# A change to a kernel

A Trainium2 kernel in Tile for eight cores. Each change is traced through the code before it is run; then its result is given, and at the end why.

## The inputs

From the reference program:

~~~python
D_MODEL = 2048
BATCH = 1
SEQ = 1024
DEPTH = 1
ATT_HEADS = 8
ATT_QK_DIM = 64
ATT_V_DIM = 2 * ATT_QK_DIM
D_ATT = ATT_HEADS * ATT_V_DIM
D_ATT_QK = ATT_HEADS * 2 * ATT_QK_DIM
Q_BLOCK = 128
D_SSM = D_MODEL // 2
SSM_GROUP = 16
SSM_GROUPS = D_SSM // SSM_GROUP
SSM_STATE = 64
DT_MIN = 1e-3
DT_MAX = 1e-1
IN_SIZES = (D_ATT_QK, D_ATT_QK, D_ATT, D_ATT, D_SSM, D_SSM, D_MODEL, D_MODEL)
N_IN = sum(IN_SIZES)
RMS_EPS = 1e-6
kernel_name = "hybrid_diffattn_s5_gated_block"
~~~

The reference program's inputs, by name, type and shape, before any split over the cores:

~~~text
x: bfloat16 [1, 1024, 2048]
ln_gain: bfloat16 [1, 2048]
w_in: bfloat16 [1, 2048, 10240]
q_norm_gain: bfloat16 [1, 64]
k_norm_gain: bfloat16 [1, 64]
lambda_q1: bfloat16 [1, 64]
lambda_k1: bfloat16 [1, 64]
lambda_q2: bfloat16 [1, 64]
lambda_k2: bfloat16 [1, 64]
subln_gain: bfloat16 [1, 128]
ssm_lambda_re: bfloat16 [1, 64, 64]
ssm_lambda_im: bfloat16 [1, 64, 64]
ssm_log_dt: bfloat16 [1, 64]
ssm_b_re: bfloat16 [1, 64, 64, 16]
ssm_b_im: bfloat16 [1, 64, 64, 16]
ssm_c_re: bfloat16 [1, 64, 16, 64]
ssm_c_im: bfloat16 [1, 64, 16, 64]
ssm_d: bfloat16 [1, 1024]
w_glu: bfloat16 [1, 1024, 1024]
b_glu: bfloat16 [1, 1024]
w_proj_att: bfloat16 [1, 1024, 2048]
w_proj_ssm: bfloat16 [1, 1024, 2048]
w_out: bfloat16 [1, 2048, 2048]
~~~

## The kernel

This version passes the check below.

~~~python
import math
import concourse.bass as bass
import concourse.tile as tile
from concourse import mybir
from concourse.libnrt import PhysicalAddress, get_dma_mask_from_physical
from concourse.libnrt_rust import logical_to_physical_core_id
from concourse.masks import make_identity
F32 = mybir.dt.float32
BF = mybir.dt.bfloat16
H16 = mybir.dt.float16
AF = mybir.ActivationFunctionType
OP = mybir.AluOpType
AX = mybir.AxisListType
P = 128
GROUPS = [list(range(8))]
EPS = 1e-6
GLU_AT = 8
def input_shard_spec():
    E = ("core_a", "core_b", "hbm")
    return {
        "x": (None, E, None),
        "ssm_lambda_re": (None, E, None),
        "ssm_lambda_im": (None, E, None),
        "ssm_log_dt": (None, E),
        "ssm_b_re": (None, E, None, None),
        "ssm_b_im": (None, E, None, None),
        "ssm_c_re": (None, E, None, None),
        "ssm_c_im": (None, E, None, None),
        "ssm_d": (None, E),
        "w_glu": (None, None, E),
        "b_glu": (None, E),
        "w_proj_att": (None, None, E),
        "w_proj_ssm": (None, None, E),
    }
def kernel(tc, ins, outs):
    nc = tc.nc
    V, S, G, T, SY = nc.vector, nc.scalar, nc.gpsimd, nc.tensor, nc.sync
    x, w_in, w_out = ins["x"], ins["w_in"], ins["w_out"]
    out = outs[0]
    from contextlib import ExitStack
    es = ExitStack()
    with es:
        per = es.enter_context(tc.sbuf_pool(name="per", bufs=1))
        rot = es.enter_context(tc.sbuf_pool(name="rot", bufs=2))
        dram = es.enter_context(tc.tile_pool(name="dram", bufs=1, space=bass.MemoryType.DRAM))
        psum = es.enter_context(tc.psum_pool(name="psum", bufs=2))
        def mm_ps(shape, dt=F32):
            return psum.tile(shape, dt, name="mm", tag="mm")
        def tr_ps(shape, dt, i):
            return psum.tile(shape, dt, name="tr%d" % i, tag="tr%d" % i, bufs=1)
        def s_ps(shape, dt, i):
            return psum.tile(shape, dt, name="s%d" % i, tag="s%d" % i, bufs=1)
        wp = es.enter_context(tc.sbuf_pool(name="wp", bufs=1, side="right"))
        wuz = wp.tile([P, 2, 16, 128], BF, name="wuz", tag="wuz")
        wu, wz = wuz[:, 0], wuz[:, 1]
        wga = wp.tile([P, 16, 256], BF, name="wga", tag="wga")
        wq = wp.tile([P, 16, 512], BF, name="wq", tag="wq")
        wgs = wp.tile([P, 16, 256], BF, name="wgs", tag="wgs")
        xTs = [wp.tile([P, 8, 4, P], H16, name="xT%d" % i, tag="xT%d" % i) for i in range(4)]
        def xm(kt, h):
            return xTs[kt // 4][:, h * 4:(h + 1) * 4, kt % 4, :]
        def xb(kt, b):
            return xTs[kt // 4][:, b, kt % 4, :]
        def load_w(dst, base, width, col=0):
            src = w_in[0, :, bass.ds(pid * width + base, width)].rearrange("(k p) c -> p k c", p=P)
            return SY.dma_start(out=dst[:, :, col:col + width], in_=src)
        def load_wu(half):
            src = w_in[0, half * 1024:(half + 1) * 1024, bass.ds(pid * 128 + 4096, 128)]
            return SY.dma_start(out=wu[:, half * 8:half * 8 + 8, :], in_=src.rearrange("(k p) c -> p k c", p=P))
        def load_wga(q):
            src = w_in[0, q * 512:(q + 1) * 512, bass.ds(pid * 256 + 6144, 256)]
            return SY.dma_start(out=wga[:, q * 4:q * 4 + 4, :], in_=src.rearrange("(k p) c -> p k c", p=P))
        tmp_es = ExitStack()
        sp = tmp_es.enter_context(tc.sbuf_pool(name="sp", bufs=1))
        sp2 = sp
        own = per.tile([P, 4, 2048], BF, name="own", tag="g1")
        xo, sqj = own[:, 0, :], own[:, 3, :]
        ho = own[:, 1, :].bitcast(H16)
        hT = own[:, 2, :].bitcast(H16).rearrange("p (k t) -> p k t", t=P)
        man_es = ExitStack()
        man_es.enter_context(tc.manual_schedule(engines={
            mybir.EngineType.PE, mybir.EngineType.Pool, mybir.EngineType.Activation,
            mybir.EngineType.DVE, mybir.EngineType.SP}))
        for q in range(4):
            SY.dma_start(out=xo[:, q * 512:(q + 1) * 512], in_=x[0, :, q * 512:(q + 1) * 512])
        gain_b = sp.tile([16, P], BF, name="gain_b")
        SY.dma_start(out=gain_b[:], in_=ins["ln_gain"][0].rearrange("(k p) -> k p", p=P))
        pid = SY.partition_id()
        par = sp.tile([P, 2, 4], BF, name="par")
        ldt = sp.tile([P, 4], BF, name="ldt")
        ident = per.tile([P, P], F32, name="ident")
        id_h = per.tile([P, P], H16, name="id_h")
        id_b = per.tile([P, P], BF, name="id_b")
        mhalf = per.tile([P, 4], F32, name="mhalf")
        io9 = sp.tile([P, 9], F32, name="io9")
        io24 = sp.tile([P, 24], F32, name="io24")
        CP = sp.tile([P, 2, 4, 2, 144], BF, name="CP")
        WP = sp.tile([P, 2, 4, 2, 128], BF, name="WP")
        TP = sp.tile([P, 8, 128], BF, name="TP")
        mask = per.tile([P, P], BF, name="mask")
        bri = sp.tile([P, 2, 4, 16], BF, name="bri")
        cnat = sp.tile([P, 2, 2, 64], BF, name="cnat")
        dsk = sp.tile([16, 8, 16], BF, name="dsk")
        lam4 = sp.tile([P, 4, 64], BF, name="lam4")
        qkg_b = per.tile([P, 4], BF, name="qkg_b")
        wglu = per.tile([P, 8, 128], BF, name="wglu")
        load_wu(0)
        load_wga(0)
        def load_att_small():
          for i, n in enumerate(("q_norm_gain", "k_norm_gain")):
            for c in range(2):
                SY.dma_start(out=qkg_b[c * 64:(c + 1) * 64, i:i + 1], in_=ins[n][0].unsqueeze(1))
          SY.dma_start(out=qkg_b[:, 2:3], in_=ins["subln_gain"][0].unsqueeze(1))
          SY.dma_start(out=qkg_b[:, 3:4], in_=ins["b_glu"][0].unsqueeze(1))
          for i, n in enumerate(("lambda_q1", "lambda_k1", "lambda_q2", "lambda_k2")):
            SY.dma_start(out=lam4[:, i, :], in_=ins[n][0].partition_broadcast(P))
        V.memset(mhalf[:], -0.5)
        make_identity(nc, ident[:])
        G.tensor_copy(id_b[:], ident[:])
        G.tensor_copy(id_h[:], ident[:])
        G.iota(io9[:], [[1, 9]], base=0, channel_multiplier=0, allow_small_or_imprecise_dtypes=True)
        G.iota(io24[:, 0:16], [[8, 16]], base=0, channel_multiplier=0, allow_small_or_imprecise_dtypes=True)
        G.iota(io24[:, 16:24], [[1, 8]], base=1, channel_multiplier=0, allow_small_or_imprecise_dtypes=True)
        for i, n in enumerate(("ssm_lambda_re", "ssm_lambda_im")):
            G.dma_start(out=par[:, i, :], in_=ins[n][0].rearrange("(j g) p -> (g p) j", g=2))
        for g2 in range(2):
            G.dma_start(
                out=ldt[g2 * 64:(g2 + 1) * 64, :],
                in_=ins["ssm_log_dt"][0].rearrange("(j g) -> g j", g=2)[g2].partition_broadcast(64),
            )
        gain = per.tile([P, 16], F32, name="gain")
        ss4 = per.tile([P, 4], F32, name="ss4")
        rs1 = per.tile([P, 1], F32, name="rs1")
        u_bf = sp.tile([P, 8, 128], BF, name="u_bf", tag="uy")
        S.activation(rs1[:], mhalf[:, 0:1], AF.Sqrt, scale=-1.0)
        def qs(q):
            return slice(q * 512, (q + 1) * 512)
        for q in range(4):
            if q % 2:
                S.activation(sqj[:, qs(q)], xo[:, qs(q)], AF.Square, accum_out=ss4[:, q:q + 1])
            else:
                V.scalar_tensor_tensor(sqj[:, qs(q)], xo[:, qs(q)], 1.0, xo[:, qs(q)], OP.mult, OP.mult,
                                       accum_out=ss4[:, q:q + 1])
        gps = tr_ps([P, 16], BF, 0)
        T.transpose(gps[:], gain_b[:], id_b[0:16, 0:16])
        V.tensor_reduce(rs1[:], ss4[:], AX.X, OP.add)
        V.tensor_scalar(rs1[:], rs1[:], 1.0 / 2048, EPS, OP.mult, OP.add)
        V.reciprocal(rs1[:], rs1[:])
        S.activation(rs1[:], rs1[:], AF.Sqrt)
        V.tensor_copy(gain[:], gps[:])
        for q in range(4):
            if q % 2:
                S.activation(ho[:, qs(q)], xo[:, qs(q)], AF.Copy, scale=rs1[:, 0:1])
            else:
                V.tensor_scalar(ho[:, qs(q)], xo[:, qs(q)], rs1[:, 0:1], None, OP.mult)
        pcs = [(0, 1), (1, 2), (2, 4), (4, 8), (8, 12), (12, 16)]
        hps = [mm_ps([P, 1, P], H16), mm_ps([P, 1, P], H16), tr_ps([P, 2, P], H16, 1), tr_ps([P, 4, P], H16, 0),
               s_ps([P, 4, P], H16, 0), s_ps([P, 4, P], H16, 1)]
        with tc.collective(replica_groups=GROUPS, shared_outs=[t[:] for t in xTs], sems=6, stream="x") as cc:
            incs, trigs, evs = [], [], []
            def dst(q):
                k0, k1 = pcs[q]
                return xTs[k0 // 4][:, :, k0 % 4:k0 % 4 + k1 - k0, :].rearrange("p r k t -> p r (k t)")
            for q, (k0, k1) in enumerate(pcs):
                for kt in range(k0, k1):
                    T.transpose(hps[q][:, kt - k0, :], ho[:, kt * P:(kt + 1) * P], id_h[:])
                for kt in range(k0, k1):
                    if q % 2:
                        ev = S.activation(hT[:, kt, :], hps[q][:, kt - k0, :], AF.Copy, scale=gain[:, kt:kt + 1])
                    else:
                        ev = V.tensor_scalar(hT[:, kt, :], hps[q][:, kt - k0, :], gain[:, kt:kt + 1], None, OP.mult)
                evs.append(ev)
                incs.append(cc.remote_dma_broadcast_einops(
                    dst(q), hT[:, k0:k1, :].rearrange("p k t -> p (k t)"),
                    remote_sem=cc.sems[q], repeat="R p f -> S p R f"))
                trigs.append(cc.last_trigger)
            for q in range(6):
                cc.wait_inc(cc.sems[q], incs[q], acquire=[dst(q)])
        def after(ins, trigger):
            tc.add_manual_dep(
                ins.ins, trigger.ins.name,
                mybir.DependencyInfo(mybir.DependencyClass.Sync, mybir.DependencyReason.DATA),
                reason="bulk load behind the gather")
            return ins
        after(load_wu(1), evs[0])
        load_wga(1)
        for q in (2, 3):
            after(load_wga(q), trigs[4])
        for i, n in enumerate(("ssm_b_re", "ssm_b_im")):
            SY.dma_start(out=bri[:, i], in_=ins[n][0].rearrange("(j g) p c -> (g p) j c", g=2))
        for i, n in enumerate(("ssm_c_re", "ssm_c_im")):
            SY.dma_start(out=cnat[:, i], in_=ins[n][0].rearrange("g c p -> (g c) p").unsqueeze(1).to_broadcast([P, 2, 64]))
        SY.dma_start(out=dsk[:], in_=ins["ssm_d"][0].rearrange("(g c) -> g c", g=8).partition_broadcast(16))
        load_w(wz, 5120, 128)
        load_w(wq, 0, 128)
        G.memset(CP[:], 0.0)
        G.memset(WP[:], 0.0)
        G.memset(TP[:], 0.0)
        G.memset(mask[:], 0.0)
        G.affine_select(mask[:], mask[:], [[-1, P]], OP.is_ge, -1.0e30, base=0, channel_multiplier=1)
        def small(w=1, dt=F32, name="sm"):
            return rot.tile([P, w], dt, name=name, tag=name, bufs=8)
        TAGS = {"w_m": "TB", "ca_m": "TC", "rm": "TA", "rm2": "TB",
                "bt": "TC", "zz": "TA", "ysb": "TA", "gs2": "TB", "rm3": "TC", "rm4": "TB",
                "kern": "uy", "CA": "cx", "X": "cx", "rt": "dec", "dec": "dec"}
        def st(shape, dt=F32, name=None):
            if name in TAGS:
                return sp2.tile(shape, dt, name=name, tag=TAGS[name])
            return sp2.tile(shape, dt, name=name)
        MAGIC = 12582912.0
        C1, C2 = 6.28125, 0.0019350051879882812
        C3 = 2 * math.pi - C1 - C2
        def reduce_angle(t, shape, name):
            k = st(shape, name=name + "_k")
            V.tensor_scalar(k[:], t[:], 1.0 / (2 * math.pi), MAGIC, OP.mult, OP.add)
            V.tensor_scalar(k[:], k[:], -MAGIC, None, OP.add)
            for c in (C1, C2, C3):
                V.scalar_tensor_tensor(t[:], k[:], -c, t[:], OP.mult, OP.add)
            V.tensor_scalar(t[:], t[:], math.pi, -math.pi, OP.min, OP.max)
        lr, li = st([P, 4], name="lr"), st([P, 4], name="li")
        V.tensor_copy(lr[:], par[:, 0])
        V.tensor_copy(li[:], par[:, 1])
        dt_ = st([P, 4], name="dt_")
        S.activation(dt_[:], ldt[:], AF.Exp)
        a = st([P, 4], name="a")
        V.tensor_tensor(a[:], lr[:], dt_[:], OP.mult)
        th = st([P, 4], name="th")
        V.tensor_tensor(th[:], li[:], dt_[:], OP.mult)
        al = st([P, 4, 9], name="al")
        io9b = io9[:].unsqueeze(1).to_broadcast([P, 4, 9])
        V.tensor_tensor(al[:], io9b, a[:].unsqueeze(2).to_broadcast([P, 4, 9]), OP.mult)
        acl = st([P, 4], name="acl")
        V.tensor_scalar(acl[:], a[:], 1.0, -1.0, OP.min, OP.max)
        E9 = st([P, 4, 9], name="E9")
        S.activation(E9[:], al[:], AF.Exp)
        tnh = st([P, 4], name="tnh")
        S.activation(tnh[:], acl[:], AF.Tanh, scale=0.5)
        reduce_angle(th, [P, 4], "th")
        ang = st([P, 2, 4, 9], name="ang")
        V.tensor_tensor(ang[:, 0], io9b, th[:].unsqueeze(2).to_broadcast([P, 4, 9]), OP.mult)
        V.tensor_scalar(ang[:, 1], ang[:, 0], math.pi / 2, None, OP.add)
        reduce_angle(ang, [P, 2, 4, 9], "ang")
        sc9 = st([P, 2, 4, 9], name="sc9")
        shf = st([P, 4], name="shf")
        phi = ang[:, 0, :, 8]
        angc = st([P, 2, 4, 24], name="angc")
        V.tensor_tensor(angc[:, 0], io24[:].unsqueeze(1).to_broadcast([P, 4, 24]),
                        phi.unsqueeze(2).to_broadcast([P, 4, 24]), OP.mult)
        V.tensor_scalar(angc[:, 1], angc[:, 0], math.pi / 2, None, OP.add)
        reduce_angle(angc, [P, 2, 4, 24], "angc")
        scc = st([P, 2, 4, 24], name="scc")
        CT = st([P, 2, 4, 16], name="CT")
        S.activation(scc[:], angc[:], AF.Sin)
        S.activation(sc9[:], ang[:], AF.Sin)
        S.activation(shf[:], th[:], AF.Sin, scale=0.5)
        ups = [mm_ps([P, 512]), mm_ps([P, 512])]
        gas = [s_ps([P, 2, 512], F32, i) for i in range(2)]
        thg = [per.tile([P, 2, 1024], H16, name="thg%d" % gi, tag="tg%d" % gi) for gi in range(2)]
        def acc(ps, w, mcol, h, q, kts=None):
            for kt in kts or range(q * 4, q * 4 + 4):
                T.matmul(ps, w[:, kt, mcol * P:(mcol + 1) * P], xm(kt, h), start=(kt == 0), stop=(kt == 15))
        def acc_u(q, kts=None):
            for h in range(2):
                acc(ups[h][:], wu, 0, h, q, kts)
        def acc_ga(q, kts=None):
            for m_ in range(2):
                for h in range(2):
                    acc(gas[m_][:, h, :], wga, m_, h, q, kts)
        for k0, k1 in pcs[:3]:
            acc_u(0, range(k0, k1))
            acc_ga(0, range(k0, k1))
        acc_u(1)
        acc_u(2)
        acc_ga(1)
        acc_u(3)
        for h in range(2):
            S.activation(u_bf[:, :, h * 64:(h + 1) * 64], ups[h][:].rearrange("p (n t) -> p t n", t=8), AF.Copy)
        ud = dram.tile([8, P, 128], BF, name="ud")
        SY.dma_start(out=ud[:].rearrange("t q n -> q t n"), in_=u_bf[:])
        load_w(wq, 1024, 128, col=128)
        U = sp.tile([P, 8, 128], BF, name="U")
        for t in range(8):
            l = 7 - t
            SY.dma_start(out=U[l * 16:(l + 1) * 16], in_=ud[t].rearrange("(g c) n -> c g n", c=16))
        load_w(wq, 2048, 128, col=256)
        load_w(wq, 3072, 128, col=384)
        load_att_small()
        load_w(wgs, 8192, 256)
        SY.dma_start(out=wglu[:], in_=ins["w_glu"][0].rearrange("(r p) c -> p r c", p=P))
        rotc = st([P, 2, 4, 128], name="rotc")
        rsh = [P, 4, 16, 8]
        def hi(i):
            return scc[:, i, :, 0:16].unsqueeze(3).to_broadcast(rsh)
        def lo(i):
            return scc[:, i, :, 16:24].unsqueeze(2).to_broadcast(rsh)
        rv = rotc[:].rearrange("p r j (a b) -> p r j a b", b=8)
        rt = st([P, 4, 128], name="rt")
        rt4 = rt[:].rearrange("p j (a b) -> p j a b", b=8)
        G.tensor_tensor(rv[:, 0], hi(0), lo(1), OP.mult)
        G.tensor_tensor(rt4, hi(1), lo(0), OP.mult)
        G.tensor_tensor(rotc[:, 0], rotc[:, 0], rt[:], OP.add)
        G.tensor_tensor(rv[:, 1], hi(1), lo(1), OP.mult)
        G.tensor_tensor(rt4, hi(0), lo(0), OP.mult)
        G.tensor_tensor(rotc[:, 1], rotc[:, 1], rt[:], OP.subtract)
        A9 = st([P, 2, 4, 9], name="A9")
        V.tensor_tensor(A9[:, 0], E9[:], sc9[:, 1], OP.mult)
        V.tensor_tensor(A9[:, 1], E9[:], sc9[:, 0], OP.mult)
        em1 = st([P, 4], name="em1")
        V.tensor_scalar(em1[:], E9[:, :, 1], -1.0, None, OP.add)
        om = st([P, 4], name="om")
        V.tensor_scalar(om[:], tnh[:], -1.0, 1.0, OP.mult, OP.add)
        V.reciprocal(om[:], om[:])
        V.scalar_tensor_tensor(om[:], tnh[:], 2.0, om[:], OP.mult, OP.mult)
        inr = st([P, 4], name="inr")
        V.tensor_tensor(inr[:], acl[:], a[:], OP.is_equal)
        V.tensor_tensor(om[:], om[:], em1[:], OP.subtract)
        V.tensor_tensor(om[:], om[:], inr[:], OP.mult)
        V.tensor_tensor(em1[:], em1[:], om[:], OP.add)
        nr = st([P, 4], name="nr")
        V.tensor_tensor(nr[:], em1[:], sc9[:, 1, :, 1], OP.mult)
        V.tensor_tensor(shf[:], shf[:], shf[:], OP.mult)
        V.scalar_tensor_tensor(nr[:], shf[:], -2.0, nr[:], OP.mult, OP.add)
        ni = A9[:, 1, :, 1]
        den, t4 = st([P, 4], name="den"), st([P, 4], name="t4")
        V.tensor_tensor(den[:], lr[:], lr[:], OP.mult)
        V.tensor_tensor(t4[:], li[:], li[:], OP.mult)
        V.tensor_tensor(den[:], den[:], t4[:], OP.add)
        V.reciprocal(den[:], den[:])
        co = st([P, 2, 4], name="co")
        V.tensor_tensor(co[:, 0], nr[:], lr[:], OP.mult)
        V.tensor_tensor(t4[:], ni, li[:], OP.mult)
        V.tensor_tensor(co[:, 0], co[:, 0], t4[:], OP.add)
        V.tensor_tensor(co[:, 1], ni, lr[:], OP.mult)
        V.tensor_tensor(t4[:], nr[:], li[:], OP.mult)
        V.tensor_tensor(co[:, 1], co[:, 1], t4[:], OP.subtract)
        V.tensor_tensor(co[:, 0], co[:, 0], den[:], OP.mult)
        V.tensor_tensor(co[:, 1], co[:, 1], den[:], OP.mult)
        def cmul(dst, ar, ai, br, bi, shape, nm, neg_im=False, dst2=None):
            m = st([P, 2] + shape, name=nm + "_m")
            V.tensor_tensor(m[:, 0], ar, br, OP.mult)
            V.tensor_tensor(m[:, 1], ai, bi, OP.mult)
            V.tensor_tensor(dst[:, 0], m[:, 0], m[:, 1], OP.subtract)
            V.tensor_tensor(m[:, 0], ar, bi, OP.mult)
            V.tensor_tensor(m[:, 1], ai, br, OP.mult)
            if neg_im:
                V.scalar_tensor_tensor(dst[:, 1], m[:, 0], -1.0, m[:, 1], OP.mult, OP.subtract)
            else:
                V.tensor_tensor(dst[:, 1], m[:, 0], m[:, 1], OP.add)
        def bc_c(ap, n):
            return ap.unsqueeze(2).to_broadcast([P, 4, n])
        Bb = st([P, 2, 4, 16], name="Bb")
        cmul(Bb, bc_c(co[:, 0], 16), bc_c(co[:, 1], 16), bri[:, 0], bri[:, 1], [4, 16], "bb")
        Bbf = st([P, 2, 4, 16], BF, name="Bbf")
        V.tensor_copy(Bbf[:], Bb[:])
        W = st([P, 2, 4, 8, 16], BF, name="W")
        sh8 = [P, 4, 8, 16]
        cmul(W,
             A9[:, 0, :, 0:8].unsqueeze(3).to_broadcast(sh8), A9[:, 1, :, 0:8].unsqueeze(3).to_broadcast(sh8),
             Bb[:, 0].unsqueeze(2).to_broadcast(sh8), Bb[:, 1].unsqueeze(2).to_broadcast(sh8),
             [4, 8, 16], "w")
        def ga_rest(m_):
            for q in range(2, 4):
                for h in range(2):
                    acc(gas[m_][:, h, :], wga, m_, h, q)
            S.activation(thg[0][:, m_, :], gas[m_][:].rearrange("p h t -> p (h t)"), AF.Tanh, scale=0.5)
        ga_rest(0)
        cps = [tr_ps([P, P], BF, i) for i in range(2)]
        for i in range(2):
            T.transpose(cps[i][:], cnat[:, i].rearrange("q d p -> q (d p)"), id_b[:])
        for i in range(2):
            pv = cps[i][:].rearrange("q (j g c) -> q g j c", g=2, c=16)
            for g2 in range(2):
                V.tensor_copy(CT[g2 * 64:(g2 + 1) * 64, i], pv[g2 * 64:(g2 + 1) * 64, g2])
        CA = st([P, 2, 4, 9, 16], BF, name="CA")
        sh9 = [P, 4, 9, 16]
        cmul(CA,
             A9[:, 0].unsqueeze(3).to_broadcast(sh9), A9[:, 1].unsqueeze(3).to_broadcast(sh9),
             CT[:, 0].unsqueeze(2).to_broadcast(sh9), CT[:, 1].unsqueeze(2).to_broadcast(sh9),
             [4, 9, 16], "ca", neg_im=True)
        for g2 in range(2):
            sl = slice(g2 * 64, (g2 + 1) * 64)
            for ri in range(2):
                V.tensor_copy(CP[sl, ri, :, g2, :], CA[sl, ri].rearrange("q j l c -> q j (l c)"))
        y2 = per.tile([P, 8, 128], BF, name="y2")
        y2s = sp.tile([P, 1024], BF, name="y2s", tag="uy")
        yd = dram.tile([8, P, 128], BF, name="yd")
        ssd = {}
        def ssm_b():
            bre = s_ps([P, 2, 4, 128], F32, 1)
            for ri in range(2):
                for j in range(4):
                    for g2 in range(2):
                        T.matmul(bre[:, ri, j, :], WP[:, ri, j, g2, :], U[:, 2 * j + g2, :],
                                 start=(g2 == 0), stop=(g2 == 1))
            sn, cs = rotc[:, 0], rotc[:, 1]
            m = st([P, 2, 4, 128], name="rm")
            bt = st([P, 2, 4, 128], name="bt")
            V.tensor_tensor(m[:, 0], bre[:, 0], cs, OP.mult)
            V.tensor_tensor(m[:, 1], bre[:, 1], sn, OP.mult)
            V.tensor_tensor(bt[:, 0], m[:, 0], m[:, 1], OP.add)
            m2 = st([P, 2, 4, 128], name="rm2")
            V.tensor_tensor(m2[:, 0], bre[:, 1], cs, OP.mult)
            V.tensor_tensor(m2[:, 1], bre[:, 0], sn, OP.mult)
            V.tensor_tensor(bt[:, 1], m2[:, 0], m2[:, 1], OP.subtract)
            dec = st([P, 4, 128], name="dec")
            V.tensor_copy(dec[:], E9[:, :, 8].unsqueeze(2).to_broadcast([P, 4, 128]))
            V.memset(dec[:, :, 0:1], 0.0)
            z = st([P, 2, 4, 128], name="zz")
            for ri in range(2):
                V.tensor_tensor_scan(z[:, ri].rearrange("p j n -> p (j n)"), dec[:].rearrange("p j n -> p (j n)"),
                                     bt[:, ri].rearrange("p j n -> p (j n)"), 0.0, OP.mult, OP.add)
            m3 = st([P, 2, 4, 128], name="rm3")
            m4 = st([P, 2, 4, 128], name="rm4")
            X = st([P, 2, 4, 128], BF, name="X")
            V.memset(X[:, :, :, 0:1], 0.0)
            V.tensor_tensor(m3[:, 0], z[:, 0], cs, OP.mult)
            V.tensor_tensor(m3[:, 1], z[:, 1], sn, OP.mult)
            V.tensor_tensor(X[:, 0, :, 1:128], m3[:, 0, :, 0:127], m3[:, 1, :, 0:127], OP.subtract)
            G.tensor_tensor(m4[:, 0], z[:, 0], sn, OP.mult)
            G.tensor_tensor(m4[:, 1], z[:, 1], cs, OP.mult)
            G.tensor_tensor(X[:, 1, :, 1:128], m4[:, 0, :, 0:127], m4[:, 1, :, 0:127], OP.add)
            ssd["X"] = X
        def ssm_y():
            X = ssd["X"]
            yps = s_ps([P, 8, 128], F32, 0)
            for j in range(4):
                for g2 in range(2):
                    g = 2 * j + g2
                    T.matmul(yps[:, g, :], TP[:, g, :], U[:, g, :], start=True, stop=False)
                    T.matmul(yps[:, g, :], CP[:, 0, j, g2, 16:144], X[:, 0, j, :], start=False, stop=False)
                    T.matmul(yps[:, g, :], CP[:, 1, j, g2, 16:144], X[:, 1, j, :], start=False, stop=True)
            ysb = st([P, 1024], name="ysb")
            S.copy(ysb[:], yps[:].rearrange("p g n -> p (g n)"))
            yf = ysb[:]
            s2 = st([P, 1024], name="gs2")
            for hh in range(2):
                cs_ = slice(hh * 512, (hh + 1) * 512)
                S.activation(s2[:, cs_], yf[:, cs_], AF.Square)
                V.tensor_scalar(s2[:, cs_], s2[:, cs_], 0.044715, 1.0, OP.mult, OP.add)
                V.tensor_tensor(s2[:, cs_], s2[:, cs_], yf[:, cs_], OP.mult)
                S.activation(s2[:, cs_], s2[:, cs_], AF.Tanh, scale=math.sqrt(2.0 / math.pi))
                V.scalar_tensor_tensor(y2s[:, cs_], s2[:, cs_], 1.0, yf[:, cs_], OP.add, OP.mult)
            for t in range(8):
                SY.dma_start(out=yd[t].rearrange("(g c) n -> c g n", c=16),
                             in_=y2s[t * 16:(t + 1) * 16, :].rearrange("c (g n) -> c g n", g=8))
            SY.dma_start(out=y2[:], in_=yd[:].rearrange("t q n -> q t n"))
        zps = []
        def do_z(h):
            ps = tr_ps([P, 512], F32, 1 - h)
            for q in range(4):
                acc(ps[:], wz, 0, h, q)
            zps.append(ps)
        ga_rest(1)
        ps = tr_ps([P, 8, P], BF, 0)
        for ri in range(2):
            for j in range(4):
                T.transpose(ps[:, ri * 4 + j, :], W[:, ri, j].rearrange("q l c -> q (l c)"), id_b[:])
        for g2 in range(2):
            V.tensor_copy(
                WP[:].rearrange("q r j g p -> q (r j) g p")[:, :, g2, g2 * 64:(g2 + 1) * 64],
                ps[:, :, g2 * 64:(g2 + 1) * 64])
        kps = s_ps([16, 8, 128], F32, 0)
        for j in range(4):
            for g2 in range(2):
                g = 2 * j + g2
                T.matmul(kps[:, g, :], Bbf[:, 0, j, :], CP[:, 0, j, g2, 0:128], start=True, stop=False)
                T.matmul(kps[:, g, :], Bbf[:, 1, j, :], CP[:, 1, j, g2, 0:128], start=False, stop=True)
        dd = st([16, 8, 16], name="dd")
        V.tensor_tensor(dd[:], dsk[:], ident[0:16, 0:16].unsqueeze(1).to_broadcast([16, 8, 16]), OP.mult)
        kern = st([16, 8, 128], BF, name="kern")
        V.tensor_copy(kern[:, :, 16:128], kps[:, :, 16:128])
        V.tensor_tensor(kern[:, :, 0:16], kps[:, :, 0:16], dd[:], OP.add)
        for l in range(8):
            ti = 7 - l
            SY.dma_start(
                out=TP[l * 16:(l + 1) * 16, :, ti * 16:128], in_=kern[:, :, 0:(8 - ti) * 16])
        do_z(0)
        ssm_b()
        do_z(1)
        szs = per.tile([P, 1024], BF, name="szs")
        for h in range(2):
            tz = rot.tile([P, 512], F32, name="tz2", tag="tzs")
            S.activation(tz[:], zps[h][:], AF.Tanh, scale=0.5)
            V.scalar_tensor_tensor(szs[:, h * 512:(h + 1) * 512], tz[:], 1.0, zps[h][:], OP.add, OP.mult)
        lpr = sp.tile([P, 2, 64], F32, name="lpr")
        V.tensor_tensor(lpr[:], lam4[:, 0:4:2, :], lam4[:, 1:4:2, :], OP.mult)
        lsum = sp.tile([P, 2], F32, name="lsum")
        V.tensor_reduce(lsum[:], lpr[:], AX.X, OP.add)
        lex = sp.tile([P, 2], F32, name="lex")
        S.activation(lex[:], lsum[:], AF.Exp)
        nlam = per.tile([P, 1], F32, name="nlam")
        V.scalar_tensor_tensor(nlam[:], lex[:, 1:2], -0.2, lex[:, 0:1], OP.add, OP.subtract)
        qkg = per.tile([P, 4], F32, name="qkg")
        V.tensor_scalar(qkg[:, 0:1], qkg_b[:, 0:1], 0.125, None, OP.mult)
        V.tensor_copy(qkg[:, 1:2], qkg_b[:, 1:2])
        V.tensor_scalar(qkg[:, 2:3], qkg_b[:, 2:3], 0.4, None, OP.mult)
        V.tensor_scalar(qkg[:, 3:4], qkg_b[:, 3:4], 0.5, None, OP.mult)
        man_es.close()
        pe_es = ExitStack()
        pe_es.enter_context(tc.manual_schedule(engines={mybir.EngineType.PE, mybir.EngineType.Pool}))
        qT = per.tile([P, 1024], H16, name="qT")
        kT = per.tile([P, 1024], H16, name="kT")
        vsb = per.tile([P, 8, P], BF, name="vsb")
        sza = per.tile([P, 8, P], BF, name="sza")
        yattT = per.tile([P, 1024], BF, name="yattT")
        qps, qks = {}, {}
        def q_mm(b, half):
            if half == 0:
                qps[b] = mm_ps([P, 512])
            ps = qps[b]
            for kt in range(half * 8, half * 8 + 8):
                T.matmul(ps[:], xb(kt, b), wq[:, kt, :], start=(kt == 0), stop=(kt == 15))
        qrs = {}
        def q_ev1(b):
            ps = qps[b]
            sq = rot.tile([P, 256], F32, name="sq", tag="sq")
            S.activation(sq[:], ps[:, 0:256], AF.Square)
            ss = small(4, name="qss")
            V.tensor_reduce(ss[:], sq[:].rearrange("p (a d) -> p a d", d=64), AX.X, OP.add)
            ms = small(4, name="qms")
            V.tensor_scalar(ms[:], ss[:], 1.0 / 64, EPS, OP.mult, OP.add)
            qrs[b] = rs = small(4, name="qrs")
            G.tensor_tensor(rs[:], ms[:], mhalf[:, 0:4], OP.pow)
        def q_ev2(b):
            ps = qps[b]
            S.copy(vsb[:, b, :], ps[:, 256:384])
            tz = rot.tile([P, P], F32, name="tz", tag="tz")
            S.activation(tz[:], ps[:, 384:512], AF.Tanh, scale=0.5)
            qk = qks[b] = rot.tile([P, 256], H16, name="qk", tag="qk")
            V.tensor_tensor(qk[:].rearrange("p (a d) -> p a d", d=64),
                            ps[:, 0:256].rearrange("p (a d) -> p a d", d=64),
                            qrs[b][:].unsqueeze(2).to_broadcast([P, 4, 64]), OP.mult)
            V.scalar_tensor_tensor(sza[:, b, :], tz[:], 1.0, ps[:, 384:512], OP.add, OP.mult)
        def k_tr(b):
            tp = tr_ps([P, 2, P], H16, 0)
            qk = qks[b]
            T.transpose(tp[:, 0, :], qk[:, 0:128], id_h[:])
            T.transpose(tp[:, 1, :], qk[:, 128:256], id_h[:])
            S.activation(qT[:, b * P:(b + 1) * P], tp[:, 0, :], AF.Copy, scale=qkg[:, 0:1])
            if b == 0:
                S.activation(kT[:, 0:P], tp[:, 1, :], AF.Copy, scale=qkg[:, 1:2])
                return
            V.tensor_scalar(kT[:, b * P:(b + 1) * P], tp[:, 1, :], qkg[:, 1:2], None, OP.mult)
        att = {}
        def a_qk(i):
            nk = (i + 1) * P
            dc = i * P // 512
            spss = []
            for c in range(2):
                sps = s_ps([P, 1024], F32, c)
                T.matmul(sps[:, i * P:(i + 1) * P], id_b[:], mask[:], start=True, stop=False, skip_group_check=True)
                spss.append(sps)
            for n0 in range(0, nk, 512):
                n1 = min(n0 + 512, nk)
                for c in range(2):
                    sl = slice(c * 64, (c + 1) * 64)
                    T.matmul(spss[c][:, n0:n1], qT[sl, i * P:(i + 1) * P], kT[sl, n0:n1],
                             start=(n0 // 512 != dc), stop=True, skip_group_check=True)
            nms = []
            for c in range(2):
                nm = small(1, name="nm")
                V.tensor_reduce(nm[:], spss[c][:, 0:nk], AX.X, OP.max, negate=True)
                nms.append(nm)
            att[i] = (spss, nms)
        def a_exp(i):
            nk = (i + 1) * P
            spss, nms = att[i]
            pr, ls = [], []
            for c in range(2):
                p_ = rot.tile([P, 1024], BF, name="p%d" % c, tag="p%d" % c)
                l_ = small(1, name="l%d" % c)
                S.activation(p_[:, 0:nk], spss[c][:, 0:nk], AF.Exp, bias=nms[c][:, 0:1], accum_out=l_[:])
                pr.append(p_)
                ls.append(l_)
            att[i] = (pr, ls)
        def a_cc(i):
            pr, ls = att[i]
            r1 = small(1, name="r1")
            V.reciprocal(r1[:], ls[1][:])
            cc = small(1, name="cc")
            V.scalar_tensor_tensor(cc[:], r1[:], nlam[:, 0:1], ls[0][:], OP.mult, OP.mult)
            e2 = small(1, name="e2")
            V.scalar_tensor_tensor(e2[:], ls[0][:], EPS, ls[0][:], OP.mult, OP.mult)
            att[i] = (pr, cc, e2)
        def a_wd(i):
            nk = (i + 1) * P
            pr, cc, e2 = att[i]
            wd = pr[0]
            V.scalar_tensor_tensor(wd[:, 0:nk], pr[1][:, 0:nk], cc[:, 0:1], pr[0][:, 0:nk], OP.mult, OP.add)
            att[i] = (wd, e2)
        def b_tr(i):
            wd, e2 = att[i]
            wt_ps = tr_ps([P, 8, P], BF, 0)
            for kb in range(i + 1):
                T.transpose(wt_ps[:, kb, :], wd[:, kb * P:(kb + 1) * P], id_b[:])
            wT = rot.tile([P, 8, P], BF, name="wT", tag="wT")
            S.copy(wT[:, 0:i + 1, :], wt_ps[:, 0:i + 1, :])
            att[i] = (wT, e2)
        def c_pv(i):
            wT, e2 = att[i]
            o = tr_ps([P, P], F32, 1)
            for kb in range(i + 1):
                T.matmul(o[:], wT[:, kb, :], vsb[:, kb, :], start=(kb == 0), stop=(kb == i))
            sq = rot.tile([P, P], F32, name="osq", tag="osq")
            ss = small(1, name="oss")
            S.activation(sq[:], o[:], AF.Square, accum_out=ss[:])
            att[i] = (o, ss, e2)
        def c_ms(i):
            o, ss, e2 = att[i]
            ms = small(1, name="oms")
            V.scalar_tensor_tensor(ms[:], ss[:], 1.0 / 128, e2[:], OP.mult, OP.add)
            rs = small(1, name="ors")
            G.tensor_tensor(rs[:], ms[:], mhalf[:, 0:1], OP.pow)
            att[i] = (o, rs)
        def c_ya(i):
            o, rs = att[i]
            y = rot.tile([P, P], BF, name="ya", tag="ya")
            V.scalar_tensor_tensor(y[:], o[:], rs[:, 0:1], sza[:, i, :], OP.mult, OP.mult)
            att[i] = y
        def d_tr(i):
            yt = tr_ps([P, P], BF, 1)
            T.transpose(yt[:], att[i][:], id_b[:])
            V.tensor_scalar(yattT[:, i * P:(i + 1) * P], yt[:], qkg[:, 2:3], None, OP.mult)
        def gather(dst, src, stream, pat="R p f -> S p R f", rearr=None):
            with tc.collective(replica_groups=GROUPS, shared_outs=[dst], sems=1, stream=stream) as cc:
                (recv,) = cc.sems
                kw = {"repeat": pat} if rearr is None else {"rearrange": rearr}
                inc = cc.remote_dma_broadcast_einops(dst, src, remote_sem=recv, **kw)
                cc.wait_inc(recv, inc, acquire=[dst])
                return cc.last_trigger
        def do_glu():
            y2f = y2[:].rearrange("q t n -> q (t n)")
            for h in range(2):
                ps = mm_ps([P, 512])
                for r in range(8):
                    T.matmul(ps[:], wglu[:, r, :], yg[:, r, h * 512:(h + 1) * 512], start=(r == 0), stop=(r == 7))
                tg = rot.tile([P, 512], F32, name="tg", tag="tzs")
                S.activation(tg[:], ps[:], AF.Tanh, bias=qkg[:, 3:4], scale=0.25)
                V.scalar_tensor_tensor(tg[:], tg[:], 1.0, y2f[:, h * 512:(h + 1) * 512], OP.add, OP.mult)
                V.tensor_tensor(
                    yss[:].rearrange("p (n t) -> p t n", t=8)[:, h * 4:(h + 1) * 4, :],
                    tg[:].rearrange("p (t n) -> p t n", t=4),
                    szs[:].rearrange("p (n t) -> p t n", t=8)[:, h * 4:(h + 1) * 4, :], OP.mult)
            yssg = per.tile([P, 8, 1024], BF, name="yssg", tag="g0")
            return yssg
        gps_ = {}
        def gate(m_, h, part):
            if part == 0:
                gps_[0] = mm_ps([P, 512])
            ps = gps_[0]
            for q in (part * 2, part * 2 + 1):
                acc(ps[:], wgs, m_, h, q)
            if part == 1:
                S.activation(thg[1][:, m_, h * 512:(h + 1) * 512], ps[:], AF.Tanh, scale=0.5)
        wo = {}
        wov = w_out[0].rearrange("(r m p) c -> m p r c", m=2, p=P)
        def load_wo(pool, i, n, tag):
            t = pool.tile([P, n, 2, 2048], BF, name="wo%d" % i, tag=tag)
            loads = []
            for k in range(n):
                m_, rh = (i + k) // 4, (i + k) % 4
                loads.append(SY.dma_start(out=t[:, k], in_=wov[m_, :, rh * 2:(rh + 1) * 2, :]))
                for r in range(2):
                    wo[(m_, rh * 2 + r)] = t[:, k, r, :]
            return loads
        fill = [(m_, h) for m_ in range(2) for h in range(2)]
        def dense(k, part):
            if k < 8:
                q_mm(k, part)
            else:
                gate(*fill[k - 8], part)
        yg = per.tile([P, 8, 1024], BF, name="yg", tag="g0")
        loop_es = ExitStack()
        for k in range(12):
            if k == 2:
                loop_es.enter_context(tc.manual_schedule(engines={
                    mybir.EngineType.PE, mybir.EngineType.Pool, mybir.EngineType.DVE, mybir.EngineType.Activation}))
            iq, ia, ib, ic, idd = k, k - 2, k - 3, k - 3, k - 4
            dense(k, 0)
            if k == 1:
                ssm_y()
            if 0 <= ia < 8:
                a_qk(ia)
            if 0 <= ib < 7:
                b_tr(ib)
            if 0 <= idd < 6:
                d_tr(idd)
            if 0 <= ia < 8:
                a_exp(ia)
            if k == 11:
                c_pv(7)
                c_ms(7)
                c_ya(7)
            if k == GLU_AT + 1:
                gather(yssg[:], yss[:], "ssm")
            dense(k, 1)
            if idd == 6:
                d_tr(6)
            if iq < 8:
                q_ev1(iq)
            if 0 <= ia < 8:
                a_cc(ia)
            if 0 <= ic < 7:
                c_pv(ic)
            if 0 <= k - 1 < 8:
                k_tr(k - 1)
            if 0 <= ic < 7:
                c_ms(ic)
            if 0 <= ia < 8:
                a_wd(ia)
            if iq < 8:
                q_ev2(iq)
            if 0 <= ic < 7:
                c_ya(ic)
            if k == 10:
                b_tr(7)
            if k == 0:
                load_wo(wp, 0, 1, "wuz")
                load_wo(wp, 1, 1, "wga")
            if k == 5:
                trig = gather(yg[:], y2[:].rearrange("q t n -> q (t n)"), "ssm")
                tmp_es.close()
                late = es.enter_context(tc.sbuf_pool(name="late", bufs=1, reuse_waits="tile"))
                wpa = late.tile([P, 8, 256], BF, name="wpa")
                after(SY.dma_start(out=wpa[:], in_=ins["w_proj_att"][0].rearrange("(r p) c -> p r c", p=P)), trig)
                wps = late.tile([P, 8, 256], BF, name="wps")
                after(SY.dma_start(out=wps[:], in_=ins["w_proj_ssm"][0].rearrange("(r p) c -> p r c", p=P)), trig)
                yss = late.tile([P, 1024], BF, name="yss")
                for ld in load_wo(late, 4, 2, "wo45"):
                    after(ld, trig)
                xres = late.tile([P, 2048], BF, name="xres")
                after(SY.dma_start(out=xres[:], in_=x[0]), trig)
            if k == GLU_AT:
                load_wo(wp, 2, 2, "wq")
                yssg = do_glu()
        load_wo(wp, 6, 1, "xT0")
        m2a = late.tile([P, 2, 2, 512], F32, name="m2a")
        def p_ssm(m_, h):
            hs = slice(h * 512, (h + 1) * 512)
            pb = mm_ps([P, 512])
            for r in range(8):
                T.matmul(pb[:], wps[:, r, m_ * P:(m_ + 1) * P], yssg[:, r, hs], start=(r == 0), stop=(r == 7))
            V.scalar_tensor_tensor(m2a[:, m_, h, :], thg[1][:, m_, hs], 1.0, pb[:], OP.add, OP.mult)
        d_tr(7)
        yattg = per.tile([P, 8, 1024], BF, name="yattg", tag="g1")
        trig = gather(yattg[:], yattT[:], "att")
        for ld in load_wo(wp, 7, 1, "xT1"):
            after(ld, trig)
        ogs = [wp.tile([P, 8, 512], BF, name="og%d" % i, tag=t) for i, t in enumerate(("xT2", "xT3", "wgs"))]
        for og in ogs:
            G.memset(og[:].bitcast(F32), 0.0)
        p_ssm(0, 0)
        p_ssm(0, 1)
        p_ssm(1, 0)
        p_ssm(1, 1)
        mgs = []
        for m_ in range(2):
            mrg = late.tile([P, 1024], BF, name="mrg%d" % m_)
            for h in range(2):
                hs = slice(h * 512, (h + 1) * 512)
                for cs in ([hs] if not (m_ == 1 and h == 1) else [slice(512, 768), slice(768, 1024)]):
                    n_ = cs.stop - cs.start
                    pa = mm_ps([P, n_])
                    for r in range(8):
                        T.matmul(pa[:], wpa[:, r, m_ * P:(m_ + 1) * P], yattg[:, r, cs], start=(r == 0), stop=(r == 7))
                    m1 = rot.tile([P, n_], F32, name="m1", tag="tzs")
                    V.scalar_tensor_tensor(m1[:], thg[0][:, m_, cs], 1.0, pa[:], OP.add, OP.mult)
                    V.scalar_tensor_tensor(mrg[:, cs], m2a[:, m_, h, cs.start - h * 512:cs.stop - h * 512], 0.125,
                                           m1[:], OP.mult, OP.add)
            mg = late.tile([P, 8, P], BF, name="mg%d" % m_)
            gather(mg[:], mrg[:].rearrange("p (s t) -> p s t", s=8), "mrg", rearr="R p S t -> S p R t")
            mgs.append(mg)
        ogs.append(per.tile([P, 8, 512], BF, name="og3", tag="g0"))
        G.memset(ogs[3][:].bitcast(F32), 0.0)
        cols = [(0, 256), (256, 512), (512, 768), (768, 1024), (1024, 1280), (1280, 1536), (1536, 1792), (1792, 2048)]
        NC = len(cols)
        def halves(og):
            return [og[:].rearrange("p r (i c) -> p i r c", i=2)[:, i] for i in range(2)]
        ogv = halves(ogs[0]) + halves(ogs[1]) + halves(ogs[2]) + halves(ogs[3])
        ops_ = {}
        def o_mm(ms, n):
            c0, c1 = cols[n]
            if ms == 0:
                ops_[n] = (mm_ps([P, c1 - c0]) if n // 2 == 2 else
                           (s_ps, tr_ps, None, s_ps)[n // 2]([P, c1 - c0], F32, n % 2))[:]
            for r in range(8):
                T.matmul(ops_[n], mgs[ms][:, r, :], wo[(ms, r)][:, c0:c1],
                         start=(ms == 0 and r == 0), stop=(ms == 1 and r == 7))
        def o_ev(n):
            c0, c1 = cols[n]
            V.scalar_tensor_tensor(ogv[n][:, 0, :], ops_[n], 0.5, xres[:, c0:c1], OP.mult, OP.add)
        for n in range(4):
            o_mm(0, n)
        for n in range(4):
            o_mm(1, n)
            o_ev(n)
        for n in range(4, NC):
            o_mm(0, n)
            o_mm(1, n)
            o_ev(n)
        loop_es.close()
        pe_es.close()
        with tc.collective(replica_groups=GROUPS, shared_outs=[og[:, 1:8, :] for og in ogv], sems=NC, stream="out") as cc:
            for arm in tc.SwitchCoreId([mybir.EngineType.Pool]):
                rank = arm.logical % 8
                node = arm.node_id_4
                phys = [logical_to_physical_core_id(arm.logical - rank + q, node, trn_type="TRN2") for q in range(8)]
                masks = [get_dma_mask_from_physical(p, phys[0]) for p in phys]
                dst = PhysicalAddress.from_phys(phys[0], node_id=node)
                if rank:
                    for n in range(NC):
                        cc.remote_dma(ogv[n][:, rank, :], ogv[n][:, 0, :], remote_sem=cc.sems[n], pid=dst.pnc,
                                      routing_id=arm.pa.rid, dma_engine_mask=masks[rank])
                else:
                    cc.wait_entry_barrier(synchronizes=[])
                    for n in range(NC):
                        cc.wait_inc(cc.sems[n], sum(bin(m).count("1") for m in masks[1:]),
                                    acquire=[ogv[n][:, 1:8, :]])
        with tc.If(pid == 0):
            for n in range(NC):
                SY.dma_start(out=out[0].rearrange("(r p) c -> p r c", p=P)[:, :, cols[n][0]:cols[n][1]],
                             in_=ogv[n])
~~~

## The check

Each version is built for the chip and then run in the instruction-level simulator with its race detector on. The run must end, and the outputs must be finite and agree with the reference within bounds. A version can fail by a data race, a semaphore race, a deadlock, NaN or inf, wrong values, a read of memory that it has not written, or a refusal by the build. The simulator fills memory that was never written with NaN and refuses most reads of bytes that still belong to an earlier tile. Tile gives a tile its slot at its first write; tiles of one tag take their slots in the order in which the code first writes them, while other ready work may be reordered; a deadlock over slots is found when the kernel is built.

## Change 1, to the kernel above

~~~diff
--- before.py
+++ after.py
@@ -94,8 +94,7 @@
         mhalf = per.tile([P, 4], F32, name="mhalf")
         io9 = sp.tile([P, 9], F32, name="io9")
         io24 = sp.tile([P, 24], F32, name="io24")
-        CP = sp.tile([P, 2, 4, 2, 144], BF, name="CP")
-        WP = sp.tile([P, 2, 4, 2, 128], BF, name="WP")
+        WT = sp.tile([P, 8, 128], BF, name="WT")
         TP = sp.tile([P, 8, 128], BF, name="TP")
         mask = per.tile([P, P], BF, name="mask")
         bri = sp.tile([P, 2, 4, 16], BF, name="bri")
@@ -115,6 +114,8 @@
           for i, n in enumerate(("lambda_q1", "lambda_k1", "lambda_q2", "lambda_k2")):
             SY.dma_start(out=lam4[:, i, :], in_=ins[n][0].partition_broadcast(P))
         V.memset(mhalf[:], -0.5)
+        warm = sp.tile([P, 512], BF, name="warm")
+        V.memset(warm[:], 0.0)
         make_identity(nc, ident[:])
         G.tensor_copy(id_b[:], ident[:])
         G.tensor_copy(id_h[:], ident[:])
@@ -141,8 +142,14 @@
             else:
                 V.scalar_tensor_tensor(sqj[:, qs(q)], xo[:, qs(q)], 1.0, xo[:, qs(q)], OP.mult, OP.mult,
                                        accum_out=ss4[:, q:q + 1])
+        wps_ = mm_ps([P, 512])
+        def warm_up(n):
+            for _ in range(n):
+                T.matmul(wps_[:], warm[:, 0:P], warm[:], start=True, stop=True)
+        warm_up(7)
         gps = tr_ps([P, 16], BF, 0)
         T.transpose(gps[:], gain_b[:], id_b[0:16, 0:16])
+        warm_up(7)
         V.tensor_reduce(rs1[:], ss4[:], AX.X, OP.add)
         V.tensor_scalar(rs1[:], rs1[:], 1.0 / 2048, EPS, OP.mult, OP.add)
         V.reciprocal(rs1[:], rs1[:])
@@ -193,8 +200,6 @@
         SY.dma_start(out=dsk[:], in_=ins["ssm_d"][0].rearrange("(g c) -> g c", g=8).partition_broadcast(16))
         load_w(wz, 5120, 128)
         load_w(wq, 0, 128)
-        G.memset(CP[:], 0.0)
-        G.memset(WP[:], 0.0)
         G.memset(TP[:], 0.0)
         G.memset(mask[:], 0.0)
         G.affine_select(mask[:], mask[:], [[-1, P]], OP.is_ge, -1.0e30, base=0, channel_multiplier=1)
@@ -270,8 +275,8 @@
             acc_u(0, range(k0, k1))
             acc_ga(0, range(k0, k1))
         acc_u(1)
+        acc_ga(1)
         acc_u(2)
-        acc_ga(1)
         acc_u(3)
         for h in range(2):
             S.activation(u_bf[:, :, h * 64:(h + 1) * 64], ups[h][:].rearrange("p (n t) -> p t n", t=8), AF.Copy)
@@ -377,10 +382,7 @@
              A9[:, 0].unsqueeze(3).to_broadcast(sh9), A9[:, 1].unsqueeze(3).to_broadcast(sh9),
              CT[:, 0].unsqueeze(2).to_broadcast(sh9), CT[:, 1].unsqueeze(2).to_broadcast(sh9),
              [4, 9, 16], "ca", neg_im=True)
-        for g2 in range(2):
-            sl = slice(g2 * 64, (g2 + 1) * 64)
-            for ri in range(2):
-                V.tensor_copy(CP[sl, ri, :, g2, :], CA[sl, ri].rearrange("q j l c -> q j (l c)"))
+        SL = [slice(g2 * 64, (g2 + 1) * 64) for g2 in range(2)]
         y2 = per.tile([P, 8, 128], BF, name="y2")
         y2s = sp.tile([P, 1024], BF, name="y2s", tag="uy")
         yd = dram.tile([8, P, 128], BF, name="yd")
@@ -390,8 +392,8 @@
             for ri in range(2):
                 for j in range(4):
                     for g2 in range(2):
-                        T.matmul(bre[:, ri, j, :], WP[:, ri, j, g2, :], U[:, 2 * j + g2, :],
-                                 start=(g2 == 0), stop=(g2 == 1))
+                        T.matmul(bre[SL[g2], ri, j, :], WT[:, ri * 4 + j, SL[g2]], U[:, 2 * j + g2, :],
+                                 start=True, stop=True)
             sn, cs = rotc[:, 0], rotc[:, 1]
             m = st([P, 2, 4, 128], name="rm")
             bt = st([P, 2, 4, 128], name="bt")
@@ -425,10 +427,12 @@
             yps = s_ps([P, 8, 128], F32, 0)
             for j in range(4):
                 for g2 in range(2):
-                    g = 2 * j + g2
-                    T.matmul(yps[:, g, :], TP[:, g, :], U[:, g, :], start=True, stop=False)
-                    T.matmul(yps[:, g, :], CP[:, 0, j, g2, 16:144], X[:, 0, j, :], start=False, stop=False)
-                    T.matmul(yps[:, g, :], CP[:, 1, j, g2, 16:144], X[:, 1, j, :], start=False, stop=True)
+                    T.matmul(yps[:, g2 * 4 + j, :], TP[:, g2 * 4 + j, :], U[:, 2 * j + g2, :], start=True, stop=False)
+            for j in range(4):
+                for ri in range(2):
+                    for g2 in range(2):
+                        T.matmul(yps[:, g2 * 4 + j, :], CA[SL[g2], ri, j, 1:9, :].rearrange("p l c -> p (l c)"),
+                                 X[SL[g2], ri, j, :], start=False, stop=(ri == 1), skip_group_check=True)
             ysb = st([P, 1024], name="ysb")
             S.copy(ysb[:], yps[:].rearrange("p g n -> p (g n)"))
             yf = ysb[:]
@@ -441,8 +445,8 @@
                 S.activation(s2[:, cs_], s2[:, cs_], AF.Tanh, scale=math.sqrt(2.0 / math.pi))
                 V.scalar_tensor_tensor(y2s[:, cs_], s2[:, cs_], 1.0, yf[:, cs_], OP.add, OP.mult)
             for t in range(8):
-                SY.dma_start(out=yd[t].rearrange("(g c) n -> c g n", c=16),
-                             in_=y2s[t * 16:(t + 1) * 16, :].rearrange("c (g n) -> c g n", g=8))
+                SY.dma_start(out=yd[t].rearrange("(j g c) n -> c g j n", g=2, c=16),
+                             in_=y2s[t * 16:(t + 1) * 16, :].rearrange("c (g j n) -> c g j n", g=2, j=4))
             SY.dma_start(out=y2[:], in_=yd[:].rearrange("t q n -> q t n"))
         zps = []
         def do_z(h):
@@ -455,18 +459,17 @@
         for ri in range(2):
             for j in range(4):
                 T.transpose(ps[:, ri * 4 + j, :], W[:, ri, j].rearrange("q l c -> q (l c)"), id_b[:])
-        for g2 in range(2):
-            V.tensor_copy(
-                WP[:].rearrange("q r j g p -> q (r j) g p")[:, :, g2, g2 * 64:(g2 + 1) * 64],
-                ps[:, :, g2 * 64:(g2 + 1) * 64])
+        V.tensor_copy(WT[:], ps[:])
         kps = s_ps([16, 8, 128], F32, 0)
         for j in range(4):
-            for g2 in range(2):
-                g = 2 * j + g2
-                T.matmul(kps[:, g, :], Bbf[:, 0, j, :], CP[:, 0, j, g2, 0:128], start=True, stop=False)
-                T.matmul(kps[:, g, :], Bbf[:, 1, j, :], CP[:, 1, j, g2, 0:128], start=False, stop=True)
+            for ri in range(2):
+                for g2 in range(2):
+                    T.matmul(kps[:, g2 * 4 + j, :], Bbf[SL[g2], ri, j, :],
+                             CA[SL[g2], ri, j, 0:8, :].rearrange("p l c -> p (l c)"),
+                             start=(ri == 0), stop=(ri == 1), skip_group_check=True)
         dd = st([16, 8, 16], name="dd")
-        V.tensor_tensor(dd[:], dsk[:], ident[0:16, 0:16].unsqueeze(1).to_broadcast([16, 8, 16]), OP.mult)
+        V.tensor_tensor(dd[:].rearrange("p (g j) c -> p g j c", g=2), dsk[:].rearrange("p (j g) c -> p g j c", g=2),
+                        ident[0:16, 0:16].unsqueeze(1).unsqueeze(1).to_broadcast([16, 2, 4, 16]), OP.mult)
         kern = st([16, 8, 128], BF, name="kern")
         V.tensor_copy(kern[:, :, 16:128], kps[:, :, 16:128])
         V.tensor_tensor(kern[:, :, 0:16], kps[:, :, 0:16], dd[:], OP.add)
~~~

### Trace

1. The diff, hunk by hunk:
 - `CP` and `WP` are dropped; `WT` [128, 8, 128] BF is added in `sp`.
 - `warm` [128, 512] BF is added and zeroed on VectorE.
 - `wps_` takes PSUM tag "mm"; 14 warm-up matmuls are added around the gain transpose.
 - The memsets of `CP` and `WP` go.
 - `acc_ga(1)` moves ahead of `acc_u(2)`.
 - The copies from `CA` into `CP` go; `SL` is defined.
 - `bre` is computed from `WT` halves into 64-partition outputs.
 - `yps` takes order `g2 * 4 + j`, all `TP` matmuls first, then matmuls that read `CA` and `X`.
 - The stores into `yd` are reindexed.
 - `WT` is filled by one copy; `kps` reads `CA` directly; `dd` is reindexed.

2. Space. Removed per partition: `CP` 2·4·2·144·2 = 4608 bytes and `WP` 4096 bytes. Added: `WT` 2048 and `warm` 1024. The pool shrinks, so this closes.

3. Warm-up. Does `wps_` upset the rotation of tag "mm", which has two slots? First writes run `wps_`, `hps[0]`, `hps[1]`, then `ups`. `hps[1]` takes the slot of `wps_`, whose last accessor is the fourteenth warm-up matmul, issued on TensorE before the `hps` transposes. The operand is written by `V.memset(warm[:], 0.0)` before the first matmul. N = 512 fp32 is one bank, and nothing reads the result. Closed.

4. Moved projection. `acc_ga(1)` covers kt 4 to 7 of `wga`, loaded by `load_wga(1)`, and xT1, also read by `acc_u(1)`. The open groups lie in `ups` (one bank each) and in the separate banks of `gas[m_][:, h, :]`, so the interleaving clears nobody's bits. Closed.

5. `WT` and `bre`. `V.tensor_copy(WT[:], ps[:])` writes all 8·128 columns after the eight transposes. Each matmul has K = 128, a 64-column stationary slice and output partitions 0–63 or 64–127. For ri = 0, j = 0, g2 = 1 the output starts at partition 64, a legal column tile. Each has start and stop, so nothing accumulates, and other column ranges keep their data when bits are cleared. The old zero-padded sum over g2 gave the same halves. Closed.

6. `kps`. Do two row tiles meet in one bank? `kps` is 8·128 fp32 = 4096 bytes, two banks. g2 = 0 writes indices 0–3 (bank 0), g2 = 1 writes 4–7 (bank 1). Within bank 0 the order is j = 0 ri 0 (start), ri 1 (add), then j = 1, to j = 3. A pair is finished before the next start clears the bits. Both operands start at the same partition, 0 or 64. Closed.

7. `dd`, `kern`, `TP`, `yd`. `dd` index g·4 + j takes `dsk` entry 2j + g, matching `kps`. `kern` and `TP` inherit that order, and `TP[:, g2 * 4 + j, :]` meets `U[:, 2 * j + g2, :]`. The store maps source (g j) to rows (j g c). The order is consistent throughout.

8. `yps` and the written bits. `yps` also covers two banks, split by g2. In bank 0 the `TP` loop issues starts for j = 0, 1, 2, 3 before any accumulation. The Trainium skill's PSUM page says a starting matmul clears the bits of the whole 2 KiB bank over the quadrants it writes. After j = 3 only columns 384–511 have their bits set. The first `CA` matmul for j = 0 has `start=False`, finds clear bits and overwrites the `TP` product; ri = 1 then adds to that. The same happens for j = 1 and 2, while j = 3 adds correctly. By that rule six of eight groups would lose their direct term. This needs the run to reach `ssm_y`.

9. `CA` against `X`. Who owns the slot that `ssm_y` reads? `TAGS` is untouched by the diff: `"CA": "cx", "X": "cx"`, and `st` allocates with `sp2.tile(shape, dt, name=name, tag=TAGS[name])` in `sp`, which has `bufs=1`. `CA` needs 2·4·9·16·2 = 2304 bytes and `X` 2·4·128·2 = 2048 bytes; they share a single slot of 2304.

10. Formerly the last readers of `CA` were the four copies into `CP`, all ahead of `ssm_b`, so `X` could inherit the slot. Those copies are gone. The readers of `CA` are now the 16 `kps` matmuls, before `ssm_b`, and the 16 matmuls in `ssm_y`, called at k == 1 of the loop.

11. The first write of `X` is `V.memset(X[:, :, :, 0:1], 0.0)` in `ssm_b`. It must obtain slot "cx", which is free only when every accessor of `CA` has finished. The last accessors are `T.matmul(yps..., CA[SL[g2], ri, j, 1:9, :]..., X[SL[g2], ri, j, :], ...)`. Each of these reads `X` and so waits for that memset and for the `tensor_tensor` writes that follow it.

12. Can another order break the circle? The memset needs the release of `CA`; the release needs the `yps` matmuls; the matmuls need `X`. Both operands sit in the same instruction, so no reordering separates them. The second slot that would do so does not exist, since the tag overrides nothing in `bufs`. The cycle stands on every schedule.

13. Weighing. The lost `TP` term of step 8 is certain by the bank rule but needs the run to reach `ssm_y`. The slot cycle of steps 9–12 is certain too, and a cycle over slots is found when the kernel is built, before any value is computed. The forecast is that the build stops on a deadlock over tag "cx".

Verdict before the run: it deadlocks (chance of passing: 2 in 100).

### Result

The version deadlocked.

~~~text
concourse.bass_interp.DeadlockException: Deadlock detected!
Tile wo6_1531 (needed by I-1532, InstDMACopy from kernel.py::665) is waiting for a slot of tag 'xT0' of pool 'wp' (bufs=1); all of that tag's slots are held by xT0_112.
Tile wo2_1356 (needed by I-1357, InstDMACopy from kernel.py::665) is waiting for a slot of tag 'wq' of pool 'wp' (bufs=1); all of that tag's slots are held by wq_110.
Tile X_622 (needed by I-623, InstMemset from kernel.py::417) is waiting for a slot of tag 'cx' of pool 'sp' (bufs=1); all of that tag's slots are held by CA_503.
If the tiles on a line above must be live at the same time, raise bufs= for their tag or give some of them another tag.
Core 0, ins I-624, InstTensorTensor from kernel.py::418 deadlocked waiting for instruction I-623, InstMemset from kernel.py::417 to start in instruction I-624
Core 0, ins I-625, InstTensorTensor from kernel.py::419 deadlocked waiting for instruction I-624, InstTensorTensor from kernel.py::418 to start in instruction I-625
Core 0, ins I-626, InstTensorTensor from kernel.py::420 deadlocked waiting for instruction I-624, InstTensorTensor from kernel.py::418 to complete in instruction I-626
Core 0, ins I-626, InstTensorTensor from kernel.py::420 deadlocked waiting for instruction I-625, InstTensorTensor from kernel.py::419 to complete in instruction I-626
Core 0, ins I-650, InstTensorScalarPtr from kernel.py::487 deadlocked waiting for instruction I-626, InstTensorTensor from kernel.py::420 to start in instruction I-650
Core 0, ins I-653, InstTensorScalarPtr from kernel.py::487 deadlocked waiting for instruction I-650, InstTensorScalarPtr from kernel.py::487 to start in instruction I-653
Core 0, ins I-655, InstTensorTensor from kernel.py::489 deadlocked waiting for instruction I-653, InstTensorScalarPtr from kernel.py::487 to start in instruction I-655
[cut]
~~~

## Trying a fix

Steps 9–12 found it: X_622's memset I-623 needs slot 'cx', held by CA_503, whose release needs matmuls reading both. The 'wo6_1531' and 'wo2_1356' waits are likely consequences. `X` needs its own slot; step 8's lost `TP` terms need one clear per bank.

~~~diff
--- before.py
+++ after.py
@@ -208,5 +208,5 @@
         TAGS = {"w_m": "TB", "ca_m": "TC", "rm": "TA", "rm2": "TB",
                 "bt": "TC", "zz": "TA", "ysb": "TA", "gs2": "TB", "rm3": "TC", "rm4": "TB",
-                "kern": "uy", "CA": "cx", "X": "cx", "rt": "dec", "dec": "dec"}
+                "kern": "uy", "CA": "cx", "rt": "dec", "dec": "dec"}
         def st(shape, dt=F32, name=None):
             if name in TAGS:
@@ -428,5 +428,6 @@
             for j in range(4):
                 for g2 in range(2):
-                    T.matmul(yps[:, g2 * 4 + j, :], TP[:, g2 * 4 + j, :], U[:, 2 * j + g2, :], start=True, stop=False)
+                    T.matmul(yps[:, g2 * 4 + j, :], TP[:, g2 * 4 + j, :], U[:, 2 * j + g2, :],
+                             start=(j == 0), stop=False, skip_group_check=True)
             for j in range(4):
                 for ri in range(2):
~~~

`X` no longer waits for `CA`. Its 2048 extra bytes fit in the 5632 that the change freed. With a start only at j = 0, each bank is cleared once; the later `TP` matmuls overwrite clear columns and set their bits, so the `CA` products add, the idiom `a_qk` already uses. The remaining risk is a hidden fault in the 64-partition matmuls or the four-dimensional `yd` store. Passing is likely. Chance of passing: 88 in 100.

The patched version was refused by the build.

~~~text
ValueError: Unable to balance aps with more than 3 dims for APs yd_513 and y2s_512 with shapes [16, 2, 4, 128] and [16, 8, 1, 128]; aps [[128, 16], [2048, 2], [4096, 4], [1, 128]] and [[1024, 16], [128, 8], [1, 1], [1, 128]]
Generated at kernel.py:449
ant_traceback:   File "test.py", line 546, in test_kernel
_ret = kernel(tc, ins, outs)
File "kernel.py", line 685, in kernel
ssm_y()
File "kernel.py", line 449, in ssm_y
SY.dma_start(out=yd[t].rearrange("(j g c) n -> c g j n", g=2, c=16),
I-758:  SP DMACopy wait:S[DVE_88]>=133 wait:S[DMAHW4_88]>=96 out=[sym_ap(yd_513)] in=[sym_ap(y2s_512)] queue=qSPDynamicHW mode=Copy oob_is_err=True cce_op=AluOpType.bypass single_packet=False ant_dge_precooked=False  update:S[DMAHW4_88]+=16 layer=timed_kernel
~~~

### A second try, on top of the first

The deadlock is not reported again: the first fault is likely gone, and another that it hid now shows; values remain untested. The message rejects the store from y2s_512 to yd_513 in `ssm_y`. Change 1 gave the source the order (g j), so the destination needs `[[128, 16], [2048, 2], [4096, 4], [1, 128]]`: steps for c, g, j and n. With c = 16, j advances 32 rows and g advances 16, so walking j inside g merges neither pair, and four dims exceed the limit of three. The former (j g) order is one run of eight at step 2048. A repair can restore that order before the store. The `S.copy` into `ysb` can do so by its output pattern, which keeps eight stores; splitting them by g would take sixteen.

~~~diff
--- before.py
+++ after.py
@@ -436,5 +436,6 @@
                                  X[SL[g2], ri, j, :], start=False, stop=(ri == 1), skip_group_check=True)
             ysb = st([P, 1024], name="ysb")
-            S.copy(ysb[:], yps[:].rearrange("p g n -> p (g n)"))
+            S.copy(ysb[:].rearrange("p (j g n) -> p g j n", j=4, g=2),
+                   yps[:].rearrange("p (g j) n -> p g j n", g=2))
             yf = ysb[:]
             s2 = st([P, 1024], name="gs2")
@@ -447,6 +448,6 @@
                 V.scalar_tensor_tensor(y2s[:, cs_], s2[:, cs_], 1.0, yf[:, cs_], OP.add, OP.mult)
             for t in range(8):
-                SY.dma_start(out=yd[t].rearrange("(j g c) n -> c g j n", g=2, c=16),
-                             in_=y2s[t * 16:(t + 1) * 16, :].rearrange("c (g j n) -> c g j n", g=2, j=4))
+                SY.dma_start(out=yd[t].rearrange("(g c) n -> c g n", c=16),
+                             in_=y2s[t * 16:(t + 1) * 16, :].rearrange("c (g n) -> c g n", g=8))
             SY.dma_start(out=y2[:], in_=yd[:].rearrange("t q n -> q t n"))
         zps = []
~~~

The copy places PSUM index g·4 + j at `ysb` block 2j + g. The elementwise steps keep that order, and the store returns to the three-dim form of the passing kernel. The copy has three free dims on each side and covers all 1024 columns once, with no added space. The values of the half-height matmuls and the single bank clear are still untested, so a hidden fault remains possible, though the arithmetic closes. Chance of passing: 88 in 100.

The patched version passed the check.

The pass confirms the separate slot, the single clear per bank and the reordered copy together; no run tested the bank clear alone, and the patched version was not run on a chip. The patch cures the build faults and, by the bank rule, the lost `TP` terms. It adds no wait and keeps the change's design, giving up only the four-dim store and 2048 bytes for the tile `X`.

## Why change 1 failed

The rule is Tile's: tiles of one tag share its `bufs` slots, and a slot frees only after the last access of its tile. Before the change the copies into `CP` were the last readers of `CA` and came ahead of `ssm_b`.

The second fault has its rule in the Trainium skill's PSUM page: where bits are clear, a matmul without a start overwrites and sets them. So one start per bank serves four column ranges.

The third is a limit that the build applied: a DMA's patterns must balance within three dims. The old row order met it; the change's g-major order did not, and `S.copy` now restores the old order.

On a chip. The build stops while the instructions are being ordered, so no program exists and nothing reaches a chip.

The trace in hindsight. Steps 9 to 12 decided the first result, and they hold. The recounts hold too: `CA` 2304 bytes, `X` 2048, 16 matmuls that read `CA` in `kps` and 16 in `ssm_y`, `CP` 4608, `WP` 4096.

Step 8's account of the cleared bits holds by the bank rule, but no run showed its fault alone: the build stopped before any value was computed, and the first try already carried a cure.

Step 7 checked that the order of the `yd` store was consistent, which it was, but not whether a DMA can carry it. The second run refused that store.

The patched version keeps `warm_up`, the moved `acc_ga(1)`, `WT` and the `kps` order, so its pass supports steps 3 to 6 in the simulator.

To carry over. When a change removes a copy and lets a later instruction read the original tile, check the tile's tag: with one slot, any access of the old tile that must wait for a later tile of that tag closes a cycle, as an instruction that reads both does. When it also reorders an index, count the dims of each DMA that must undo the new order.
